# A change to a kernel

A Trainium2 kernel in raw Bass. Each change is traced through the code before it is run; then its result is given, and at the end why.

## The inputs

From the reference program:

~~~python
D_MODEL = 1024
BATCH = 1
SEQ = 256
DEPTH = 1
DEC_BATCH = 8
DEC_SEQ = 1
PAST_LEN = 2048
PAGE_SIZE = 128
HEAD_DIM = 64
N_HEADS = 8
ATTN_W = N_HEADS * HEAD_DIM
N_IDX_HEADS = 8
IDX_DIM = 64
TOPK_MAX = 256
N_MEM = 256
N_MEM_HEADS = 4
MEM_W = N_MEM_HEADS * HEAD_DIM
CONV_W = 256
CONV_K = 3
N_BRANCH = 3
N_GROUPS = 4
EXPERTS_PER_GROUP = 8
N_EXPERTS = N_GROUPS * EXPERTS_PER_GROUP
TOP_E = 2
D_EXPERT = 256
ROPE_THETA = 10000.0
ALPHA = (2.0 * DEPTH) ** 0.25
BETA = (8.0 * DEPTH) ** -0.25
QBLOCK = 32
LN_EPS = 1e-5
NEG = -1e30
SPLIT_SIZES = (CONV_W, CONV_W, CONV_W, ATTN_W, ATTN_W, ATTN_W,
               N_IDX_HEADS * IDX_DIM, IDX_DIM, N_IDX_HEADS, MEM_W, N_BRANCH * D_MODEL)
D_IN = sum(SPLIT_SIZES)
kernel_name = "hybrid_conv_dsa_mem_hiermoe_step"
~~~

The reference program's inputs, by name, type and shape:

~~~text
x_prompt: float32 [1, 256, 1024]
x_sample: float32 [8, 1, 1024]
mem_prompt: float32 [1, 256, 1024]
cache_k: float32 [1, 160, 128, 8, 64]
cache_v: float32 [1, 160, 128, 8, 64]
cache_k_idx: float32 [1, 160, 128, 64]
state_conv: float32 [1, 8, 2, 256]
cache_mem_k: float32 [1, 8, 256, 4, 64]
cache_mem_v: float32 [1, 8, 256, 4, 64]
page_table: int32 [8, 16]
w_in: float32 [1, 1024, 6216]
b_gate: float32 [1, 3072]
conv_w: float32 [1, 3, 256]
w_br_conv: float32 [1, 256, 1024]
w_br_attn: float32 [1, 512, 1024]
w_br_mem: float32 [1, 256, 1024]
w_o: float32 [1, 1024, 1024]
w_mem_k: float32 [1, 1024, 256]
w_mem_v: float32 [1, 1024, 256]
ln1_g: float32 [1, 1024]
ln1_b: float32 [1, 1024]
w_group: float32 [1, 1024, 4]
b_group: float32 [1, 4]
w_expert: float32 [1, 1024, 32]
b_expert: float32 [1, 32]
w_up: float32 [1, 32, 1024, 512]
w_down: float32 [1, 32, 256, 1024]
ln2_g: float32 [1, 1024]
ln2_b: float32 [1, 1024]
~~~

## The kernel

This version passes the check below. Parts that the changes do not touch are left out, as marked.

~~~python
from contextlib import ExitStack
import concourse.bass as bass
import numpy as np
from concourse import mybir
F32 = mybir.dt.float32
I32 = mybir.dt.int32
U32 = mybir.dt.uint32
ALU = mybir.AluOpType
ACT = mybir.ActivationFunctionType
AX = mybir.AxisListType
D = 1024
KT = D // 128
SEQ, NS = 256, 8
# ... lines 14 to 17 left out
NMH = 4
# ... lines 19 to 23 left out
NE, GRP, EPG, DE = 32, 4, 8, 256
CAP = 32
QUADS = NE // 4
ROUNDS = -(-(SEQ + NS) // CAP)
NEG = -1e30
DROPPED = -3e38
ALPHA = 2.0 ** 0.25
EPS = 1e-5
TW = 288
# ... lines 33 to 41 left out
NWS = 8
UPS, WPQ = 4, 6
WIDE = 4096
PAIRS = QUADS // 2
# ... lines 46 to 52 left out
def const_table():
# ... lines 54 to 65 left out
    valid = np.ones((128, 3), np.float32)
    valid[NS:, 2] = 0
    parts = {
# ... lines 69 to 77 left out
        "delta": grp[:, None] == np.arange(8)[None, :],
        "iota": np.broadcast_to(np.arange(128), (128, 128)),
        "slot": np.arange(16)[None, :] * 16 + (p % 16)[:, None],
# ... lines 81 to 88 stand in the diff
    where, at = {}, 0
    for name, a in parts.items():
        where[name] = (at, a.shape[1])
        at += a.shape[1]
    return where, np.concatenate([np.asarray(a, np.float32) for a in parts.values()], 1)
def layer(nc, a, o):
# ... lines 95 to 97 left out
    with ctx:
        def sb(name, words, dt=F32):
            return ctx.enter_context(nc.sbuf_tensor(name, [128, words], dt))
        def sem(name):
            return ctx.enter_context(nc.semaphore(name))
        cst = sb("cst", nconst)
        ring = sb("ring", SLOTS * UNIT)
        proj_t = sb("proj", 3 * G0)
        gate_t = sb("gates", 2 * 3 * D + 768)
# ... lines 107 to 109 left out
        outT_t = work[:, KT * TW + 3 * D:KT * TW + 3 * D + 8 * TW]
# ... lines 111 to 113 left out
        cnt_u = sb("cnt_u", 1, U32)
        bank = [ctx.enter_context(nc.psum_tensor(f"bank{i}", [128, 512], F32)) for i in range(8)]
        def c(name):
            at, w = where[name]
            return cst[:, at:at + w]
        ident = c("ident")
        ones = c("ones")
        proj = proj_t[:, :].rearrange("p (t n) -> p t n", t=3)
# ... lines 122 to 132 left out
        scA, scB = ring[:, A0:A0 + 8192], ring[:, A0 + 8192:A0 + 16384]
# ... lines 134 to 137 left out
        memT = scB[:, 5120:7168].rearrange("p (k n) -> p k n", k=KT)
        Ahi = scB[:, 0:2048].rearrange("p (g s) -> p g s", s=16)
        Alo = scB[:, 2048:4096].rearrange("p (g s) -> p g s", s=16)
# ... lines 141 to 147 stand in the diff
            words[name] = x_t[:, at:at + n]
            at += n
# ... lines 150 to 164 left out
        def mi(words):
            at = used[0]
            used[0] += words
            assert used[0] <= 2600, used[0]
            return misc[:, at:at + words]
# ... lines 170 to 172 left out
        tmp = mi(1024).rearrange("p (t n) -> p t n", t=2)
        small = mi(64)
        stT = mi(32)
# ... lines 176 to 181 stand in the diff
        mv_tok = proj[:, 0:2, CC0:CC0 + 256]
        causal = c("causal").rearrange("p (t n) -> p t n", t=2)
# ... lines 184 to 204 left out
        T_JOBS = [((lambda k: lambda t: memtok[:, t, 128 * k:128 * k + 128])(k), False, [(memT[:, k, :], 0, 256)])
# ... lines 206 to 218 left out
        xres = x_t[:, :].rearrange("p (t n) -> p t n", t=3)
        lng, lnb = proj_t[:, 4096:5120], proj_t[:, 5120:6144]
# ... lines 221 to 227 stand in the diff
        ln2g, ln2b = gate_t[:, 4096:5120], gate_t[:, 5120:6144]
        Ssl = gate_t[:, 6144:6912].rearrange("p (t n) -> p t n", t=3)
        xTe = [work[:, 2304 + 2048 * i:4352 + 2048 * i].rearrange("p (k n) -> p k n", k=KT) for i in range(2)]
        SG = work[:, 6400:7168].rearrange("p (t n) -> p t n", t=3)
# ... lines 232 to 238 left out
        wslot = [wide(2), wide(3), proj_t[:, 0:WIDE], wide(0), wide(1), wide(4), wide(5), proj_t[:, WIDE:2 * WIDE]]
        cst_in, x_in, page_in, kidx_in = sem("cst_in"), sem("x_in"), sem("page_in"), sem("kidx_in")
        id_in, x2_in, xs_in = sem("id_in"), sem("x2_in"), sem("xs_in")
        mem_in, small_in, cmk_in, cmv_in = sem("mem_in"), sem("small_in"), sem("cmk_in"), sem("cmv_in")
        knew_in, kg_in, vg_in, xres_in, ln_in = (sem(n) for n in ("knew_in", "kg_in", "vg_in", "xres_in", "ln_in"))
# ... lines 244 to 248 left out
        st_ps, st_sb, qr_ps, kg_used, xr_ready = (sem(n) for n in ("st_ps", "st_sb", "qr_ps", "kg_used", "xr_ready"))
        rep_ps, rep_sb = sem("rep_ps"), sem("rep_sb")
        kt_ps, kt_sb, ks_ps, ks_sb = sem("kt_ps"), sem("kt_sb"), sem("ks_ps"), sem("ks_sb")
        cnt_sb, cnt_ps = sem("cnt_sb"), sem("cnt_ps")
        comp_in, comp_ps = sem("comp_in"), sem("comp_ps")
        idx_ready = sem("idx_ready")
        tr_ps, tr_sb = sem("tr_ps"), sem("tr_sb")
        is_ps, is_act, is_dve = sem("is_ps"), sem("is_act"), sem("is_dve")
        bias_ready = sem("bias_ready")
        at_s, at_m, at_e, at_p, at_t, at_pt, at_v, at_oe = (sem(n) for n in (
            "at_s", "at_m", "at_e", "at_p", "at_t", "at_pt", "at_v", "at_oe"))
        sa_d, sa_p, sa_a = sem("sa_d"), sem("sa_p"), sem("sa_a")
        br_ps, br_done, att_ready = sem("br_ps"), sem("br_done"), sem("att_ready")
# ... lines 262 to 267 stand in the diff
            "pair_s", "pair_g", "gat_ps", "gat_sb", "gt_ps", "gt_sb"))
        up_th, up_h, ht2_ps, ht2_sb, y_act, y_dve, comb, pad_h = (sem(n) for n in (
            "up_th", "up_h", "ht2_ps", "ht2_sb", "y_act", "y_dve", "comb", "pad_h"))
        used_w, exp_ready, new_zero = sem("used_w"), sem("exp_ready"), sem("new_zero")
        more_s, more_gx, more_xe, more_th, more_h, more_ht, more_hts, more_y, more_c, more_add = (
            sem(n) for n in ("more_s", "more_gx", "more_xe", "more_th", "more_h", "more_ht", "more_hts", "more_y",
                             "more_c", "more_add"))
        dloop, dmid, rnd = sem("dloop"), sem("dmid"), sem("rnd")
        y_ready, out_done = sem("y_ready"), sem("out_done")
        o_v, o_mem, o_conv = sem("o_v"), sem("o_mem"), sem("o_conv")
        dchain, achain = sem("dchain"), sem("achain")
# ... lines 279 to 285 left out
        def unit_loads(n):
            dst = slot(unit_slot(n))
            if n < 2 * MEMC:
                col, w = CHUNKS[n // 2]
                k0 = 4 * (n % 2)
                return [(dst[:, 0:4 * w].rearrange("p (k n) -> p k n", k=4),
                         w_in[128 * k0:128 * (k0 + 4), col:col + w].rearrange("(k p) n -> p k n", p=128))]
            if n < NU_GATE:
                k0 = 4 * (n % 2)
# ... lines 295 to 314 left out
        def _(sp):
# ... lines 316 to 329 left out
            def expert_unit(w, u, e0):
# ... lines 331 to 337 left out
                sp.dma_start(d, s[:, :, at:at + 1024]).then_inc(quad_in[w], 16)
            for n in range(QUADS * WPQ):
                w = n % NWS
                if n == 0:
                    sp.wait_ge(sa_p, SA_VALUES)
# ... lines 343 to 349 stand in the diff
                    sp.wait_ge(used_w, n - NWS + 1)
                expert_unit(w, n % WPQ, 4 * (n // WPQ))
            sp.wait_ge(route_ready, 1)
            most = sp.value_load(cnt_u[0:1, 0:1], min_val=0, max_val=SEQ + NS)
            with sp.If(most > CAP):
                with sp.Fori(0, ROUNDS - 1) as r:
                    with sp.Fori(0, QUADS) as q:
                        for u in range(WPQ):
                            sp.wait_ge(used_w, WPQ * (QUADS * r + q) + (QUADS - 1) * WPQ + u + 1)
                            expert_unit(RING6[u], u, 4 * q)
        @block.tensor
        def _(pe):
            mm = nc.tensor.matmul
            def tr(out, in_, n=128):
                return nc.tensor.transpose(out, in_, ident[0:n, 0:n])
# ... lines 365 to 472 left out
            def turn_job(n):
                src, samples, _ = T_JOBS[n]
# ... lines 475 to 480 left out
                for t in range(2):
                    last = tr(b[:, 128 * t:128 * t + 128], src(t))
# ... lines 483 to 492 stand in the diff
                    mm(bank[2][:, 0:512], c("rep16")[0:NS, :], proj[0:NS, 2, Q0:Q0 + 512], start=True, stop=True)\
# ... lines 494 to 499 left out
            def sample_max(s, heads):
                pe.wait_ge(sa_d, 6 * s + 1)
                tr(bank[7][0:heads, 0:128], mxs[:, 0:heads]).then_inc(sa_p, 1)
# ... lines 503 to 642 left out
            def branch_tile(j):
# ... lines 644 to 650 left out
                k0, nk = ((0, 2), (6, 2), (2, 4))[br]
# ... lines 652 to 695 left out
            wo_first(KT - 1).then_inc(wo_ps, 1)
            for k in range(KT):
                w = wo(k)
                for j in range(4):
# ... lines 700 to 779 stand in the diff
                    m = 128 if t < 2 else NS
                    last = tr(bank[7][:, 128 * t:128 * t + m],
                              SG[0:m, t, 4 * CAP * (q % 2):4 * CAP * (q % 2) + 4 * CAP], m)
# ... lines 783 to 788 left out
            def combine(q):
                pe.wait_ge(y_act, q + 1)
# ... lines 791 to 800 left out
                for j in range(4):
                    last = mm(bank[4][32 * j:32 * j + NS, 0:256], g_[:, 256:264], Ysb[:, 256 * j:256 * j + 256],
                              start=first, stop=end)
                last.then_inc(comb, 1)
# ... lines 805 to 811 stand in the diff
                    pe.wait_ge(quad_in[n % NWS], 16 * (n // NWS) + 16)
                    for dh in range(2):
                        for j in range(4):
# ... lines 815 to 828 stand in the diff
                mid_turn(q)
# ... lines 830 to 833 left out
            def more(it):
# ... lines 835 to 845 left out
                for u in range(UPS):
                    w4 = wslot[RING6[u]].rearrange("p (j r n) -> p j r n", j=4, r=2)
# ... lines 848 to 859 left out
                for f in range(2):
                    w4 = wslot[RING6[UPS + f]].rearrange("p (j d n) -> p j d n", j=4, d=2)
# ... lines 862 to 866 left out
                    last.then_inc(used_w, 1)
                pe.wait_ge(more_y, it + 1)
                n = 0
                for t in range(3):
                    m = 128 if t < 2 else NS
                    for dh in range(2):
                        if n >= 3:
                            pe.wait_ge(more_add, 6 * it + n - 1)
# ... lines 875 to 880 stand in the diff
                    with pe.Fori(0, QUADS) as q:
                        more(QUADS * r + q)
        @block.scalar
        def _(act):
# ... lines 885 to 887 left out
            for p in (1, 3):
                act.wait_ge(xt_ps, p + 1)
                act.activation(xT[:, 2 * p:2 * p + 2, 0:256],
                               bank[XBANK[p]][:, :].rearrange("p (k n) -> p k n", k=2), ACT.Copy).then_inc(xt_sa, 1)
# ... lines 892 to 897 stand in the diff
                                  a["conv_w"][0][:, 128 * cc:128 * cc + 128].rearrange("j p -> p j"))\
                        .then_inc(small_in, 16)
            act.dma_start(memtok, a["mem_prompt"][0].rearrange("(t p) n -> p t n", p=128)).then_inc(mem_in, 16)
            for g in range(16):
# ... lines 902 to 904 left out
                act.activation(kt4[g % 2], bank[7][:, :], ACT.Copy).then_inc(kt_sb, 1)
            for i in range(2):
                act.dma_start(cmem[i].rearrange("p i n -> p (i n)"),
                              a[("cache_mem_k", "cache_mem_v")[i]][0].rearrange("b (l i) h d -> (b l) (i h d)", i=16))\
# ... lines 909 to 914 stand in the diff
                b = bank[TBANK[n % 2]] if n < NTA else bank[2 + n % 2]
                for dst, lo, hi in T_JOBS[n][2]:
                    last = act.activation(dst, b[:, lo:hi], ACT.Copy)
# ... lines 918 to 986 left out
            act.activation(xres[:, 0:2, :], xres[:, 0:2, :], ACT.Copy, scale=ALPHA).then_inc(xr_ready, 1)
            act.activation(xres[0:NS, 2, :], xres[0:NS, 2, :], ACT.Copy, scale=ALPHA).then_inc(xr_ready, 1)
            def std(i, t):
                act.wait_ge(var_ready, i)
                m = 128 if t < 2 else NS
                act.activation(stats[0:m, 40 + t:41 + t], stats[0:m, 36 + t:37 + t], ACT.Sqrt).then_inc(std_ready, 1)
            def h_turned(i, t):
                for half in range(2):
                    act.wait_ge(ht_ps, i + half)
# ... lines 996 to 1028 stand in the diff
                    gathered(q // 2 + 1, q % 2)
                act.wait_ge(ht2_ps, q + 1)
                act.activation(hT2.rearrange("p f n -> p (f n)"), bank[5][:, 0:256], ACT.Copy).then_inc(ht2_sb, 1)
                act.wait_ge(used_w, WPQ * (q + 1))
                act.activation(Ysb[:, 0:512], bank[6][:, :], ACT.Copy).then_inc(y_act, 1)
            def more(it):
# ... lines 1035 to 1038 left out
                act.activation(GT[0], bank[4][:, 0:264], ACT.Copy).then_inc(more_xe, 1)
                act.wait_ge(used_w, WPQ * QUADS + WPQ * it + UPS)
                act.activation(th, bank[2][:, 0:256], ACT.Tanh, scale=0.5).then_inc(more_th, 1)
                act.wait_ge(more_ht, it + 1)
                act.activation(hT2.rearrange("p f n -> p (f n)"), bank[3][:, 0:256], ACT.Copy).then_inc(more_hts, 1)
# ... lines 1044 to 1049 stand in the diff
                    with act.Fori(0, QUADS) as q:
                        more(QUADS * r + q)
            for t in range(3):
                act.wait_ge(var_ready, 4 + t)
                m = 128 if t < 2 else NS
                act.activation(stats[0:m, 40 + t:41 + t], stats[0:m, 36 + t:37 + t], ACT.Sqrt).then_inc(std_ready, 1)
# ... lines 1056 to 1111 left out
        def _(dve):
            V = nc.vector
            counts = {}
            def link(ins, s=dchain):
                counts[s.name] = counts.get(s.name, 0) + 1
                ins.then_inc(s, 1)
                dve.wait_ge(s, counts[s.name])
            def tt(out, x, y, op, s=dchain):
                link(V.tensor_tensor(out, x, y, op), s)
            def ts(out, x, s1, s2=None, op0=ALU.mult, op1=None, s=dchain):
                if op1 is None:
                    link(V.tensor_scalar(out, x, s1, None, op0), s)
                else:
                    link(V.tensor_scalar(out, x, s1, s2, op0, op1), s)
# ... lines 1126 to 1139 left out
            def rope(out, x, m, t, w, buf):
                n = w // HD
                x_, o_, b_ = heads_of(x), heads_of(out), heads_of(buf)
# ... lines 1143 to 1149 left out
            def samples_in(i):
                col, w = CHUNKS[i]
                for j in range(4):
                    ins = V.tensor_copy(proj[0:NS, 2, col + j * w // 4:col + (j + 1) * w // 4],
                                        bank[4 + i % 2][32 * j:32 * j + NS, 0:w // 4])
                return ins
            def evacuate(i):
                dve.wait_ge(unit_used, 2 * i + 2)
                bk = [bank[2 * (i % 2 if i < MEMC else 0) + t] for t in range(2)]
                if i == MEMC:
                    for t in range(2):
                        V.tensor_copy(mv_tok[:, t, :], bk[t][:, 256:512])
                        ins = V.tensor_copy(mk_tok[:, t, :], bk[t][:, 0:256])
# ... lines 1163 to 1333 left out
            for i in range(6):
                ask()
                mem_dot(8 + i)
                if i < 2:
                    mem_dot(14 + i)
# ... lines 1339 to 1345 stand in the diff
            dve.wait_ge(qr_ps, 1)
            link(V.tensor_copy(qrep, bank[2][:, :]))
# ... lines 1348 to 1409 left out
            link(V.tensor_scalar(gt[:, 0:128], c("iota"), small[:, 44:45], None, ALU.add), comp_in)
# ... lines 1411 to 1469 left out
            def head_out(n):
                dve.wait_ge(at_v, n + 2)
                dst = memoT[:, n // 2, 0:256] if n < NMH else attnT[:, (n - NMH) // 2, 0:256]
# ... lines 1473 to 1524 left out
            def ln_stats(x3, t, base):
                m = 128 if t < 2 else NS
                st = stats[0:m, 0:12]
                for i in range(2):
# ... lines 1529 to 1628 stand in the diff
                    link(V.tensor_tensor(s8[:, t], pos8[:, t].unsqueeze(2).broadcast_to([128, 8, CAP]), io8,
                                         ALU.is_equal), pair_s if t == 2 else dchain)
            def gates_of(pair):
                gat8 = gatew[:, :, 8 * pair:8 * pair + 8]
# ... lines 1633 to 1641 stand in the diff
                link(V.scalar_tensor_tensor(hm, th, 1.0, bank[5][:, 0:256], ALU.add, ALU.mult))
                link(V.scalar_tensor_tensor(hmid, hm, 0.5, bank[5][:, 256:512], ALU.mult, ALU.mult), up_h)
                if q % 2 == 1 and q + 1 < QUADS:
                    p = (q + 1) // 2
# ... lines 1646 to 1652 stand in the diff
            for t in range(2):
                dve.wait_ge(comb, QUADS + t)
                for dh in range(2):
                    cs = slice(512 * dh, 512 * dh + 512)
# ... lines 1657 to 1659 left out
            for j in range(4):
                cs = slice(256 * j, 256 * j + 256)
                link(V.scalar_tensor_tensor(y3[0:NS, 2, cs], h3[0:NS, 2, cs], ALPHA, bank[4][32 * j:32 * j + NS, 0:256],
                                            ALU.mult, ALU.add), more_add if j == 3 else dchain)
            def more(it, e0, round_):
                dve.wait_ge(rnd, round_)
                pos4 = posm[:, :, bass.ds(e0, 4)]
# ... lines 1667 to 1673 stand in the diff
                dve.wait_ge(dloop, 5 * it + 3)
                for t in range(3):
                    V.tensor_tensor(g4[:, t], gat4[:, t].unsqueeze(2).broadcast_to([128, 4, CAP]), s4[:, t], ALU.mult)\
# ... lines 1677 to 1727 left out
~~~

## The check

Each version is built for the chip and then run in the instruction-level simulator with its race detector on. The run must end, and the outputs must be finite and agree with the reference within bounds. A version can fail by a data race, a semaphore race, a deadlock, NaN or inf, wrong values, a read of memory that it has not written, or a refusal by the build. The simulator fills memory that was never written with NaN and refuses most reads of bytes that still belong to an earlier tile.

## Change 1, to the kernel above

~~~diff
--- before.py
+++ after.py
@@ -81,8 +81,8 @@
         "last": (p % 16 == 15)[:, None],
         "first": (p % 16 == 0)[:, None],
         "rank4": np.broadcast_to(4 - np.arange(4), (128, 4)),
-        "rank8": np.broadcast_to(8 - np.arange(8), (128, 8)),
-        "valid": valid,
+        "tri8": np.broadcast_to((np.arange(8)[None, :] < np.arange(8)[:, None]).reshape(1, 64), (128, 64)),
+        "most2": 2 * valid,
         "even": (grp % 2 == 0)[:, None],
         "odd": (grp % 2 == 1)[:, None],
     }
@@ -141,7 +141,7 @@
         Ahi4, Alo4 = (x.rearrange("p (c g r) s -> p c g (r s)", c=4, r=2) for x in (Ahi, Alo))
         Kg = scB.rearrange("p (i n) -> p i n", n=AW)
         state = scB[:, 7680:8192]
-        brow = scB[:, 7168:7296]
+        brow, lnrow = scB[:, 7168:7296], scB[:, 7296:7424]
         words = {}
         at = 0
         for name, n in (("kt", 1024), ("weighted", 512), ("ki2", 256), ("QB", 128), ("Wsel", 64)):
@@ -176,6 +176,8 @@
         convw = mi(6)
         wi_s = mi(24)
         stats = mi(64)
+        lnT = mi(16)
+        wsum = mi(72)
         posm = tmp[:, 0, 0:96].rearrange("p (t n) -> p t n", t=3)
         gatew = tmp[:, 0, 96:192].rearrange("p (t n) -> p t n", t=3)
         mk_tok = tmp[:, :, 0:256]
@@ -221,7 +223,11 @@
         wr = proj_t[:, 8192:8192 + KT * 36].rearrange("p (k n) -> p k n", k=KT)
         rb = proj_t[:, 8480:8516]
         lg = proj_t[:, 8516:8624].rearrange("p (t n) -> p t n", t=3)
-        rt = proj_t[:, 8624:8624 + 700]
+        rt = proj_t[:, 8624:8624 + 760]
+        wb_ = rt[:, 400:400 + KT * 36].rearrange("p (k n) -> p k n", k=KT)
+        c1n, c0 = rt[:, 688:724], rt[:, 724:760]
+        ytmp = gate_t[:, 3072:4096]
+        wsp = outT_t[:, 0:384]
         hT = xT
         h3 = gate_t[:, 0:3072].rearrange("p (t n) -> p t n", t=3)
         Ysb = gate_t[:, 3072:4096]
@@ -262,6 +268,8 @@
         m_ready, wo_ps = sem("m_ready"), sem("wo_ps")
         var_ready, std_ready = sem("var_ready"), sem("std_ready")
         h_ready, ht_ps, ht_sb, lg_ps = sem("h_ready"), sem("ht_ps"), sem("ht_sb"), sem("lg_ps")
+        r_ready, c_ready, c_ps, e_ready, cnt2_ps = (sem(n) for n in ("r_ready", "c_ready", "c_ps", "e_ready", "cnt2_ps"))
+        first_s, first_ps, first_sb = sem("first_s"), sem("first_ps"), sem("first_sb")
         mask_ready, pos_ps, route_ready = sem("mask_ready"), sem("pos_ps"), sem("route_ready")
         quad_in = [sem(f"quad_in{i}") for i in range(NWS)]
         pair_s, pair_g, gat_ps, gat_sb, gt_ps, gt_sb = (sem(n) for n in (
@@ -343,7 +351,7 @@
                 if n == 3:
                     sp.wait_ge(br_ps, NT)
                 if n == 5:
-                    sp.wait_ge(wo_ps, 3)
+                    sp.wait_ge(wo_ps, 4)
                 if n == 7:
                     sp.wait_ge(h_ready, 3)
                 if n >= NWS:
@@ -483,10 +491,11 @@
                 if samples:
                     last = tr(b[:, 256:264], src(2), NS)
                 last.then_inc(tr_ps, 1)
-            pe.wait_ge(small_in, 64)
+            pe.wait_ge(small_in, 96)
             for i in range(4):
                 tr(bank[7][:, 256 + 8 * i:264 + 8 * i], state[0:NS, 128 * i:128 * i + 128], NS)
-            tr(bank[7][:, 288:312], brow[0:24, :], 24).then_inc(st_ps, 1)
+            tr(bank[7][:, 288:312], brow[0:24, :], 24)
+            tr(bank[7][:, 312:328], lnrow[0:16, :], 16).then_inc(st_ps, 1)
             for n in range(NTA):
                 if n == 12:
                     pe.wait_ge(proj_free, MEMC)
@@ -700,80 +709,100 @@
                     last = mm(bank[4][32 * j:32 * j + NS, 0:256], mT[k][:, 256:264], w[:, 256 * j:256 * j + 256],
                               start=(k == 0), stop=(k == KT - 1))
             last.then_inc(wo_ps, 1)
-            for dh in range(2):
-                for k in range(KT):
+            def wo_second(dh, k0, k1):
+                for k in range(k0, k1):
                     last = mm(bank[2 + dh][:, :], mT[k][:, 128:256], wo(k)[:, 512 * dh:512 * dh + 512],
                               start=(k == 0), stop=(k == KT - 1))
-            last.then_inc(wo_ps, 1)
-            def h_turn(t):
-                for k in range(KT):
-                    last = tr(bank[5 + k // 4][:, 128 * (k % 4):128 * (k % 4) + 128], h3[:, t, 128 * k:128 * k + 128])
-                    if k % 4 == 3:
-                        last.then_inc(ht_ps, 1)
-            def logits(t):
+                return last
+            def r_turn(t, half):
+                for k in range(4 * half, 4 * half + 4):
+                    last = tr(bank[5 + half][:, 128 * (k % 4):128 * (k % 4) + 128], h3[:, t, 128 * k:128 * k + 128])
+                last.then_inc(ht_ps, 1)
+            def logits(t, out, k0=0, k1=KT):
                 m = 128 if t < 2 else NS
-                for k in range(KT):
-                    last = mm(bank[0][0:m, 36 * t:36 * t + 36], hT[:, k, 128 * t:128 * t + m], wr[:, k, :],
-                              start=(k == 0), stop=(k == KT - 1))
+                for k in range(k0, k1):
+                    last = mm(out[0:m, :], hT[:, k, 128 * t:128 * t + m], wr[:, k, :], start=(k == 0), stop=(k == KT - 1))
                 return last
-            pe.wait_ge(h_ready, 1)
-            h_turn(0)
-            pe.wait_ge(h_ready, 2)
+            pe.wait_ge(r_ready, 1)
+            r_turn(0, 0)
+            r_turn(0, 1)
+            wo_second(0, 0, KT).then_inc(wo_ps, 1)
+            pe.wait_ge(r_ready, 2)
             for k in range(KT):
                 last = tr(bank[7][:, 8 * k:8 * k + 8], h3[0:NS, 2, 128 * k:128 * k + 128], NS)
             last.then_inc(ht_ps, 1)
-            pe.wait_ge(ht_sb, 2)
-            pe.wait_ge(ln_in, 16 * 6)
-            logits(0)
+            pe.wait_ge(c_ready, 1)
+            mm(bank[1][:, 0:72], ones[:, 0:128], wsum, start=True, stop=True).then_inc(c_ps, 1)
             pe.wait_ge(ht_sb, 3)
-            logits(2)
-            pe.wait_ge(h_ready, 3)
-            h_turn(1)
+            logits(0, bank[0][:, 0:36])
+            logits(2, bank[0][:, 72:108]).then_inc(lg_ps, 1)
+            wo_second(1, 0, 4)
+            pe.wait_ge(r_ready, 3)
+            r_turn(1, 0)
+            wo_second(1, 4, KT).then_inc(wo_ps, 1)
+            pe.wait_ge(r_ready, 4)
+            r_turn(1, 1)
+            pe.wait_ge(ht_sb, 4)
+            logits(1, bank[7][:, 128:164], 0, 4)
             pe.wait_ge(ht_sb, 5)
-            logits(1).then_inc(lg_ps, 1)
+            logits(1, bank[7][:, 128:164], 4, KT).then_inc(lg_ps, 1)
             pe.wait_ge(mask_ready, 1)
-            mask = rt[:, 0:96].rearrange("p (t n) -> p t n", t=3)
+            mask = rt[:, 0:96]
+            mm(bank[1][:, 0:96], c("tri"), mask, start=True, stop=False)
+            mm(bank[1][:, 32:96], ones[:, 0:128], mask[:, 0:64], start=False, stop=False)
+            mm(bank[1][:, 64:96], ones[:, 0:128], mask[:, 0:32], start=False, stop=True).then_inc(pos_ps, 1)
             for t in range(3):
-                for s in range(t + 1):
-                    mm(bank[1][:, 32 * t:32 * t + 32], c("tri") if s == t else ones[:, 0:128], mask[:, s, :],
-                       start=(s == 0), stop=(s == t))
-            for s in range(3):
-                last = mm(bank[1][:, 96:128], ones[:, 0:128], mask[:, s, :], start=(s == 0), stop=(s == 2))
-            last.then_inc(pos_ps, 1)
-            pe.wait_ge(route_ready, 1)
+                last = mm(bank[0][:, 0:32], ones[:, 0:128], mask[:, 32 * t:32 * t + 32], start=(t == 0), stop=(t == 2))
+            last.then_inc(cnt2_ps, 1)
+            def first_gather(q, i):
+                if i == 0:
+                    pe.wait_ge(first_s, q + 1)
+                if q == 0 and i == 0:
+                    pe.wait_ge(h_ready, 3)
+                if 4 * q + i >= 2:
+                    pe.wait_ge(first_sb, 4 * q + i - 1)
+                for kk in range(2):
+                    k = 2 * i + kk
+                    for t in range(3):
+                        last = mm(bank[6 + i % 2][:, 128 * kk:128 * kk + 128], h3[:, t, k::KT],
+                                  Ssl[:, t, 128 * q:128 * q + 128], start=(t == 0), stop=(t == 2))
+                last.then_inc(first_ps, 1)
             def gather(pair, half):
-                pe.wait_ge(pair_s, pair + 1)
+                pe.wait_ge(pair_s, pair)
                 for i in range(2):
-                    n = 4 * pair + 2 * half + i
+                    n = 4 * (pair - 1) + 2 * half + i
                     if n >= 2:
                         pe.wait_ge(gat_sb, n - 1)
-                    if pair:
-                        q = 2 * (pair - 1) + half
-                        if i == 0 and q:
-                            pe.wait_ge(y_act, q)
-                        if i == 1:
-                            pe.wait_ge(gt_sb, q + 1)
+                    q = 2 * (pair - 1) + half
+                    if i == 0 and q:
+                        pe.wait_ge(y_act, q)
+                    if i == 1:
+                        pe.wait_ge(gt_sb, q + 1)
                     for kk in range(2):
                         k = 4 * half + 2 * i + kk
                         for t in range(3):
                             last = mm(bank[6 + i][:, PC * kk:PC * kk + PC], h3[:, t, k::KT],
                                       Ssl[:, t, :], start=(t == 0), stop=(t == 2))
                     last.then_inc(gat_ps, 1)
+            def up_unit(q, u):
+                n = WPQ * q + u
+                w4 = wslot[n % NWS].rearrange("p (j r n) -> p j r n", j=4, r=2)
+                pe.wait_ge(quad_in[n % NWS], 16 * (n // NWS) + 16)
+                for r in range(2):
+                    k = 2 * u + r
+                    for j in range(4):
+                        s0 = 4 * CAP * (q % 2) + CAP * j
+                        last = mm(bank[5][32 * j:32 * j + 32, :], xTe[q // 2 % 2][:, k, s0:s0 + CAP], w4[:, j, r, :],
+                                  start=(k == 0), stop=(k == KT - 1))
+                last.then_inc(used_w, 1)
             def up(q):
-                if q:
-                    pe.wait_ge(ht2_sb, q)
-                pe.wait_ge(gat_sb, 4 * (q // 2) + 4)
+                pe.wait_ge(ht2_sb, q)
+                if q == 1:
+                    pe.wait_ge(first_sb, 8)
+                else:
+                    pe.wait_ge(gat_sb, 4 * (q // 2))
                 for u in range(UPS):
-                    n = WPQ * q + u
-                    w4 = wslot[n % NWS].rearrange("p (j r n) -> p j r n", j=4, r=2)
-                    pe.wait_ge(quad_in[n % NWS], 16 * (n // NWS) + 16)
-                    for r in range(2):
-                        k = 2 * u + r
-                        for j in range(4):
-                            s0 = 4 * CAP * (q % 2) + CAP * j
-                            last = mm(bank[5][32 * j:32 * j + 32, :], xTe[q // 2 % 2][:, k, s0:s0 + CAP], w4[:, j, r, :],
-                                      start=(k == 0), stop=(k == KT - 1))
-                    last.then_inc(used_w, 1)
+                    up_unit(q, u)
             def gate_turn(q):
                 pe.wait_ge(pair_g, q // 2 + 1)
                 for t in range(3):
@@ -805,7 +834,7 @@
             def down(q):
                 pe.wait_ge(ht2_sb, q + 1)
                 pe.wait_ge(gt_sb, q + 1)
-                pe.wait_ge(gat_sb, min(4 * PAIRS, 4 + 2 * (q + 1)))
+                pe.wait_ge(gat_sb, min(4 * (PAIRS - 1), 2 * (q + 1)))
                 for f in range(2):
                     n = WPQ * q + UPS + f
                     w4 = wslot[n % NWS].rearrange("p (j d n) -> p j d n", j=4, d=2)
@@ -815,14 +844,21 @@
                             last = mm(bank[6 + dh][32 * j:32 * j + 32, :], hT2[:, f, 32 * j:32 * j + 32],
                                       w4[:, j, dh, :], start=(f == 0), stop=(f == 1))
                     last.then_inc(used_w, 1)
-            gather(0, 0)
-            gather(0, 1)
+            first_gather(0, 0)
+            first_gather(0, 1)
+            for u in range(UPS):
+                pe.wait_ge(first_sb, u + 1)
+                up_unit(0, u)
+                if u < 2:
+                    first_gather(0, u + 2)
+            for i in range(4):
+                first_gather(1, i)
             for q in range(QUADS):
-                up(q)
                 if q:
+                    up(q)
                     pe.wait_ge(y_dve, q)
                 else:
-                    pe.wait_ge(gat_sb, 4)
+                    pe.wait_ge(first_sb, 8)
                 gate_turn(q)
                 if q + 2 < QUADS:
                     gather(q // 2 + 1, q % 2)
@@ -875,6 +911,7 @@
                         mm(bank[(7, 0, 1)[n % 3]][0:m, :], GT[0][:, 128 * t:128 * t + m], Ysb[:, 512 * dh:512 * dh + 512],
                            start=True, stop=True).then_inc(more_c, 1)
                         n += 1
+            pe.wait_ge(route_ready, 1)
             most = pe.value_load(cnt_u[0:1, 0:1], min_val=0, max_val=SEQ + NS)
             with pe.If(most > CAP):
                 with pe.Fori(0, ROUNDS - 1) as r:
@@ -892,6 +929,9 @@
             act.wait_ge(unit_sem(1), UC[1])
             act.dma_start(state[0:NS, :], a["state_conv"][0].rearrange("b r n -> b (r n)")).then_inc(small_in, 16)
             act.dma_start(brow[0:24, :], a["b_gate"][0].rearrange("(c p) -> c p", p=128)).then_inc(small_in, 16)
+            for i in range(2):
+                act.dma_start(lnrow[8 * i:8 * i + 8, :], a[("ln1_g", "ln1_b")[i]][0].rearrange("(k p) -> k p", p=128))\
+                    .then_inc(small_in, 16)
             with nc.allow_non_contiguous_dma(reason="six columns"):
                 for cc in range(2):
                     act.dma_start(convw[:, 3 * cc:3 * cc + 3],
@@ -909,6 +949,7 @@
                     .then_inc((cmk_in, cmv_in)[i], 16)
             act.wait_ge(st_ps, 1)
             act.activation(stT, bank[7][:, 256:288], ACT.Copy)
+            act.activation(lnT, bank[7][:, 312:328], ACT.Copy)
             act.activation(bg, bank[7][:, 288:312], ACT.Copy, scale=0.5).then_inc(st_sb, 1)
             def turned(n):
                 act.wait_ge(tr_ps, n + 1)
@@ -996,33 +1037,36 @@
                     act.activation(hT[:, 4 * half:4 * half + 4, 128 * t:128 * t + 128],
                                    bank[5 + half][:, :].rearrange("p (k n) -> p k n", k=4), ACT.Copy).then_inc(ht_sb, 1)
             std(1, 0)
+            h_turned(1, 0)
             std(2, 2)
-            h_turned(1, 0)
             act.wait_ge(ht_ps, 3)
             act.activation(hT[:, :, 256:264], bank[7][:, 0:64].rearrange("p (k n) -> p k n", k=KT),
                            ACT.Copy).then_inc(ht_sb, 1)
+            h_turned(4, 1)
             std(3, 1)
-            h_turned(4, 1)
-            act.wait_ge(mask_ready, 1)
-            e_ = rt[:, 96:108].rearrange("p (t n) -> p t n", t=3)
-            act.activation(e_, e_, ACT.Exp)
-            e2 = rt[:, 108:111]
-            act.activation(e2, e2, ACT.Exp).then_inc(exp_ready, 1)
-            act.wait_ge(wo_ps, 3)
+            act.wait_ge(e_ready, 1)
+            act.activation(rt[:, 96:132], rt[:, 96:132], ACT.Exp).then_inc(exp_ready, 1)
+            act.wait_ge(wo_ps, 4)
             act.dma_start(ln2g, a["ln2_g"].broadcast_to([128, D])).then_inc(ln2_in, 16)
             act.dma_start(ln2b, a["ln2_b"].broadcast_to([128, D])).then_inc(ln2_in, 16)
-            act.wait_ge(route_ready, 1)
             def gathered(pair, half):
                 for i in range(2):
-                    act.wait_ge(gat_ps, 4 * pair + 2 * half + i + 1)
+                    act.wait_ge(gat_ps, 4 * (pair - 1) + 2 * half + i + 1)
                     k = 4 * half + 2 * i
                     act.activation(xTe[pair % 2][:, k:k + 2, :].rearrange("p k n -> p (k n)"), bank[6 + i][:, :],
                                    ACT.Copy).then_inc(gat_sb, 1)
-            gathered(0, 0)
-            gathered(0, 1)
+            def first_gathered(q, i):
+                act.wait_ge(first_ps, 4 * q + i + 1)
+                act.activation(xTe[0][:, 2 * i:2 * i + 2, 128 * q:128 * q + 128],
+                               bank[6 + i % 2][:, 0:256].rearrange("p (k n) -> p k n", k=2), ACT.Copy).then_inc(first_sb, 1)
+            for i in range(4):
+                first_gathered(0, i)
             for q in range(QUADS):
                 act.wait_ge(used_w, WPQ * q + UPS)
                 act.activation(th, bank[5][:, 0:256], ACT.Tanh, scale=0.5).then_inc(up_th, 1)
+                if q == 0:
+                    for i in range(4):
+                        first_gathered(1, i)
                 act.wait_ge(gt_ps, q + 1)
                 act.activation(GT[q % 2], bank[7][:, 0:264], ACT.Copy).then_inc(gt_sb, 1)
                 if q + 2 < QUADS:
@@ -1044,6 +1088,7 @@
                 act.wait_ge(used_w, WPQ * QUADS + WPQ * it + WPQ)
                 act.activation(Ysb[:, 0:512], bank[5][:, :], ACT.Copy)
                 act.activation(Ysb[:, 512:1024], bank[6][:, :], ACT.Copy).then_inc(more_y, 1)
+            act.wait_ge(route_ready, 1)
             most = act.value_load(cnt_u[0:1, 0:1], min_val=0, max_val=SEQ + NS)
             with act.If(most > CAP):
                 with act.Fori(0, ROUNDS - 1) as r:
@@ -1339,7 +1384,7 @@
                 take()
             link(V.memset(zc[:, :, 0:2], 0.0))
             dve.wait_ge(tr_sb, 18)
-            dve.wait_ge(small_in, 64)
+            dve.wait_ge(small_in, 96)
             dve.wait_ge(st_sb, 1)
             sample_max(NMH, 16, None)
             dve.wait_ge(o_conv, 48)
@@ -1529,100 +1574,131 @@
                     link(V.bn_stats(st[:, 6 * i:6 * i + 6], x3[0:m, t, 512 * i:512 * i + 512]))
                 link(V.bn_aggr(stats[0:m, 44 + 2 * t:46 + 2 * t], st))
                 ts(stats[0:m, 36 + t:37 + t], stats[0:m, 45 + 2 * t:46 + 2 * t], EPS, None, ALU.add, s=var_ready)
-            def ln_finish(x3, t, turn_, lng, lnb, done_sem):
+            def ln_centre(x3, t, lng, out):
                 m = 128 if t < 2 else NS
-                x_ = x3[0:m, t, :]
-                link(V.scalar_tensor_tensor(x_, x_, stats[0:m, 44 + 2 * t:45 + 2 * t], lng[0:m, :],
+                link(V.scalar_tensor_tensor(out[0:m, :], x3[0:m, t, :], stats[0:m, 44 + 2 * t:45 + 2 * t], lng[0:m, :],
                                             ALU.subtract, ALU.mult))
+            def ln_scale(x3, t, turn_, lnb, centred, done_sem):
+                m = 128 if t < 2 else NS
+                link(V.scalar_tensor_tensor(x3[0:m, t, :], centred[0:m, :], stats[0:m, 40 + t:41 + t], lnb[0:m, :],
+                                            ALU.mult, ALU.add), done_sem)
+            def ln_rstd(t, turn_):
+                m = 128 if t < 2 else NS
                 dve.wait_ge(std_ready, turn_)
                 link(V.reciprocal(stats[0:m, 40 + t:41 + t], stats[0:m, 40 + t:41 + t]))
-                link(V.scalar_tensor_tensor(x_, x_, stats[0:m, 40 + t:41 + t], lnb[0:m, :], ALU.mult, ALU.add), done_sem)
-            def residual(t):
-                for dh in range(2):
-                    cs = slice(512 * dh, 512 * dh + 512)
-                    link(V.scalar_tensor_tensor(h3[:, t, cs], bank[2 * t + dh][:, :], 0.5, xres[:, t, cs],
-                                                ALU.mult, ALU.add))
+            def ln_finish(x3, t, turn_, lng, lnb, done_sem):
+                ln_centre(x3, t, lng, x3[:, t, :])
+                ln_rstd(t, turn_)
+                ln_scale(x3, t, turn_, lnb, x3[:, t, :], done_sem)
+            def residual(t, dh, s=dchain):
+                cs = slice(512 * dh, 512 * dh + 512)
+                link(V.scalar_tensor_tensor(h3[:, t, cs], bank[2 * t + dh][:, :], 0.5, xres[:, t, cs],
+                                            ALU.mult, ALU.add), s)
+            def logit(t, src):
+                m = 128 if t < 2 else NS
+                link(V.scalar_tensor_tensor(lg[0:m, t, :], c1n[0:m, :], stats[0:m, 44 + 2 * t:45 + 2 * t], src[0:m, :],
+                                            ALU.mult, ALU.add))
+                link(V.scalar_tensor_tensor(lg[0:m, t, :], lg[0:m, t, :], stats[0:m, 40 + t:41 + t], c0[0:m, :],
+                                            ALU.mult, ALU.add))
             dve.wait_ge(xr_ready, 2)
             dve.wait_ge(ln_in, 16 * 6)
+            link(V.memset(lg.rearrange("p t n -> p (t n)"), 0.0))
+            for src, dst in ((1, wb_), (0, wr)):
+                tt(dst, wr, lnT[:, 8 * src:8 * src + 8].unsqueeze(2).broadcast_to([128, KT, 36]), ALU.mult)
+            link(V.tensor_reduce(wsum[:, 0:36], wr.rearrange("p k n -> p n k"), AX.X, ALU.add))
+            link(V.tensor_reduce(wsum[:, 36:72], wb_.rearrange("p k n -> p n k"), AX.X, ALU.add), c_ready)
             dve.wait_ge(wo_ps, 1)
-            residual(0)
+            residual(0, 0)
+            residual(0, 1, r_ready)
             ln_stats(h3, 0, 0)
-            ln_finish(h3, 0, 1, lng, lnb, h_ready)
+            ln_centre(h3, 0, lng, ytmp)
+            ln_rstd(0, 1)
+            dve.wait_ge(ht_ps, 2)
+            ln_scale(h3, 0, 1, lnb, ytmp, h_ready)
             dve.wait_ge(wo_ps, 2)
             dve.wait_ge(pad_h, 1)
             for j in range(4):
                 cs = slice(256 * j, 256 * j + 256)
                 link(V.scalar_tensor_tensor(h3[0:NS, 2, cs], bank[4][32 * j:32 * j + NS, 0:256], 0.5,
-                                            xres[0:NS, 2, cs], ALU.mult, ALU.add))
+                                            xres[0:NS, 2, cs], ALU.mult, ALU.add), r_ready if j == 3 else dchain)
             ln_stats(h3, 2, 0)
-            ln_finish(h3, 2, 2, lng, lnb, h_ready)
-            dve.wait_ge(wo_ps, 3)
-            residual(1)
-            ln_stats(h3, 1, 0)
-            ln_finish(h3, 1, 3, lng, lnb, h_ready)
-            link(V.memset(lg.rearrange("p t n -> p (t n)"), 0.0))
+            ln_centre(h3, 2, lng, ytmp)
+            ln_rstd(2, 2)
+            dve.wait_ge(ht_ps, 3)
+            ln_scale(h3, 2, 2, lnb, ytmp, h_ready)
+            dve.wait_ge(c_ps, 1)
+            ts(c1n, bank[1][:, 0:36], -1.0)
+            tt(c0, bank[1][:, 36:72], rb, ALU.add)
             dve.wait_ge(lg_ps, 1)
-            for t in range(3):
-                m = 128 if t < 2 else NS
-                tt(lg[0:m, t, :], bank[0][0:m, 36 * t:36 * t + 36], rb[0:m, :], ALU.add)
+            logit(0, bank[0][:, 0:36])
+            logit(2, bank[0][:, 72:108])
+            for dh in range(2):
+                dve.wait_ge(wo_ps, 3 + dh)
+                residual(1, dh, r_ready)
+                link(V.bn_stats(stats[:, 6 * dh:6 * dh + 6], h3[:, 1, 512 * dh:512 * dh + 512]))
+            link(V.bn_aggr(stats[:, 46:48], stats[:, 0:12]))
+            ts(stats[:, 37:38], stats[:, 47:48], EPS, None, ALU.add, s=var_ready)
+            ln_centre(h3, 1, lng, ytmp)
+            ln_rstd(1, 3)
+            dve.wait_ge(lg_ps, 2)
+            logit(1, bank[7][:, 128:164])
             mask = rt[:, 0:96].rearrange("p (t g e) -> p t g e", t=3, g=GRP)
             eg = rt[:, 96:108].rearrange("p (t n) -> p t n", t=3)
-            e2 = rt[:, 108:111]
-            m3 = rt[:, 112:115]
-            oh4 = rt[:, 116:128].rearrange("p (t n) -> p t n", t=3)
-            les = rt[:, 128:152].rearrange("p (t n) -> p t n", t=3)
-            t8 = rt[:, 152:176].rearrange("p (t n) -> p t n", t=3)
-            oh1 = rt[:, 176:200].rearrange("p (t n) -> p t n", t=3)
-            oh2 = rt[:, 200:224].rearrange("p (t n) -> p t n", t=3)
-            m1, m2, w3 = rt[:, 224:227], rt[:, 228:231], rt[:, 232:235]
-            t12 = rt[:, 236:248].rearrange("p (t n) -> p t n", t=3)
-            t96 = rt[:, 256:352].rearrange("p (t g e) -> p t g e", t=3, g=GRP)
+            e8 = rt[:, 108:132].rearrange("p (t n) -> p t n", t=3)
+            m3, m1, w3 = rt[:, 132:135], rt[:, 136:139], rt[:, 140:143]
+            oh4 = rt[:, 144:156].rearrange("p (t n) -> p t n", t=3)
+            les = rt[:, 156:180].rearrange("p (t n) -> p t n", t=3)
+            pick = rt[:, 180:204].rearrange("p (t n) -> p t n", t=3)
+            rank = rt[:, 204:228].rearrange("p (t n) -> p t n", t=3)
+            t12 = rt[:, 228:240].rearrange("p (t n) -> p t n", t=3)
+            tge = rt[:, 240:336].rearrange("p (t e g) -> p t e g", t=3, g=GRP)
+            more8, same8 = (wsp[:, 192 * i:192 * i + 192].rearrange("p (t i j) -> p t i j", t=3, i=8) for i in range(2))
             def b3(x, n):
                 return x.unsqueeze(2).broadcast_to([128, 3, n])
-            def one_hot(out, x, mx, n, rank, t_):
-                link(V.tensor_reduce(mx, x, AX.X, ALU.max))
-                tt(t_, x, b3(mx, n), ALU.is_equal)
-                tt(t_, t_, c(rank).unsqueeze(1).broadcast_to([128, 3, n]), ALU.mult)
-                link(V.tensor_reduce(w3, t_, AX.X, ALU.max))
-                tt(out, t_, b3(w3, n), ALU.is_equal)
             lgg = lg[:, :, 0:4]
-            one_hot(oh4, lgg, m3, 4, "rank4", t12)
+            link(V.tensor_reduce(m3, lgg, AX.X, ALU.max))
+            tt(t12, lgg, b3(m3, 4), ALU.is_equal)
+            tt(t12, t12, c("rank4").unsqueeze(1).broadcast_to([128, 3, 4]), ALU.mult)
+            link(V.tensor_reduce(w3, t12, AX.X, ALU.max))
+            tt(oh4, t12, b3(w3, 4), ALU.is_equal)
+            tt(tge, lg[:, :, 4:36].rearrange("p t (g e) -> p t e g", g=GRP),
+               oh4.unsqueeze(2).broadcast_to([128, 3, 8, 4]), ALU.mult)
+            link(V.tensor_reduce(les, tge, AX.X, ALU.add))
+            other8 = les.unsqueeze(2).broadcast_to([128, 3, 8, 8])
+            this8 = les.unsqueeze(3).broadcast_to([128, 3, 8, 8])
+            V.tensor_tensor(more8, other8, this8, ALU.is_gt)
+            tt(same8, other8, this8, ALU.is_equal)
+            tt(same8, same8, c("tri8").rearrange("p (i j) -> p i j", i=8).unsqueeze(1).broadcast_to([128, 3, 8, 8]),
+               ALU.mult)
+            tt(more8, more8, same8, ALU.add)
+            link(V.tensor_reduce(rank, more8, AX.X, ALU.add))
+            tt(pick, rank, b3(c("most2"), 8), ALU.is_lt)
+            tt(mask, pick.unsqueeze(2).broadcast_to([128, 3, GRP, 8]), oh4.unsqueeze(3).broadcast_to([128, 3, GRP, 8]),
+               ALU.mult, mask_ready)
             tt(eg, lgg, b3(m3, 4), ALU.subtract)
-            link(V.memset(les.rearrange("p t n -> p (t n)"), 0.0))
-            for g in range(GRP):
-                tt(t8, lg[:, :, 4 + 8 * g:12 + 8 * g], oh4[:, :, g:g + 1].broadcast_to([128, 3, 8]), ALU.mult)
-                tt(les, les, t8, ALU.add)
-            one_hot(oh1, les, m1, 8, "rank8", t8)
-            ts(t8, oh1, NEG)
-            tt(les, les, t8, ALU.add)
-            one_hot(oh2, les, m2, 8, "rank8", t8)
-            tt(e2, m2, m1, ALU.subtract)
-            tt(t8, oh1, oh2, ALU.add)
-            tt(oh4, oh4, b3(c("valid"), 4), ALU.mult)
-            for g in range(GRP):
-                ins = V.tensor_tensor(mask[:, :, g, :], t8, oh4[:, :, g:g + 1].broadcast_to([128, 3, 8]), ALU.mult)
-            link(ins, mask_ready)
+            link(V.tensor_reduce(m1, les, AX.X, ALU.max))
+            tt(e8, les, b3(m1, 8), ALU.subtract, e_ready)
+            ln_scale(h3, 1, 3, lnb, ytmp, h_ready)
+            dve.wait_ge(pos_ps, 1)
+            link(V.scalar_tensor_tensor(posm.rearrange("p t n -> p (t n)"), bank[1][:, 0:96], 1.0, rt[:, 0:96],
+                                        ALU.add, ALU.mult))
+            s8 = Ssl.rearrange("p t (e s) -> p t e s", e=8)
+            g8 = SG.rearrange("p t (e s) -> p t e s", e=8)
+            io8 = c("iota")[:, 1:CAP + 1].unsqueeze(1).broadcast_to([128, 8, CAP])
+            for q in range(2):
+                link(V.tensor_tensor(s8[:, :, 4 * q:4 * q + 4, :],
+                                     posm[:, :, 4 * q:4 * q + 4].unsqueeze(3).broadcast_to([128, 3, 4, CAP]),
+                                     io8[:, 0:4, :].unsqueeze(1).broadcast_to([128, 3, 4, CAP]), ALU.is_equal), first_s)
             dve.wait_ge(exp_ready, 1)
             link(V.tensor_reduce(w3, eg, AX.X, ALU.add))
-            ts(m3, e2, 1.0, None, ALU.add)
-            tt(w3, w3, m3, ALU.mult)
+            tt(e8, e8, pick, ALU.mult)
+            link(V.tensor_reduce(m1, e8, AX.X, ALU.add))
+            ts(m1, m1, 0.5, None, ALU.max)
+            tt(w3, w3, m1, ALU.mult)
             link(V.reciprocal(w3, w3))
-            tt(oh2, oh2, b3(e2, 8), ALU.mult)
-            tt(oh1, oh1, oh2, ALU.add)
-            tt(oh1, oh1, b3(w3, 8), ALU.mult)
-            gw4 = gatew.rearrange("p t (g e) -> p t g e", g=GRP)
-            for g in range(GRP):
-                link(V.tensor_tensor(gw4[:, :, g, :], oh1, oh4[:, :, g:g + 1].broadcast_to([128, 3, 8]), ALU.mult))
-            dve.wait_ge(pos_ps, 1)
-            mk3 = rt[:, 0:96].rearrange("p (t n) -> p t n", t=3)
-            ts(posm.rearrange("p t n -> p (t n)"), bank[1][:, 0:96], 1.0e4, None, ALU.add)
-            tt(posm, posm, mk3, ALU.mult)
-            ts(posm, posm, -1.0e4, None, ALU.add)
-            link(V.tensor_reduce(m1[:, 0:1], bank[1][:, 96:128], AX.X, ALU.max))
-            link(V.tensor_copy(cnt_u[:, :], m1[:, 0:1]), route_ready)
-            s8 = Ssl.rearrange("p t (e s) -> p t e s", e=8)
-            g8 = SG.rearrange("p t (e s) -> p t e s", e=8)
-            io8 = c("iota")[:, 0:CAP].unsqueeze(1).broadcast_to([128, 8, CAP])
+            tt(e8, e8, b3(w3, 8), ALU.mult)
+            tt(gatew.rearrange("p t (g e) -> p t g e", g=GRP), e8.unsqueeze(2).broadcast_to([128, 3, GRP, 8]),
+               oh4.unsqueeze(3).broadcast_to([128, 3, GRP, 8]), ALU.mult)
             def slots_of(pair):
                 pos8 = posm[:, :, 8 * pair:8 * pair + 8]
                 for t in range(3):
@@ -1633,9 +1709,11 @@
                 for t in range(3):
                     link(V.tensor_tensor(g8[:, t], gat8[:, t].unsqueeze(2).broadcast_to([128, 8, CAP]), s8[:, t],
                                          ALU.mult), pair_g if t == 2 else dchain)
-            slots_of(0)
             gates_of(0)
-            dve.wait_ge(gat_ps, 4)
+            dve.wait_ge(cnt2_ps, 1)
+            link(V.tensor_reduce(m1[:, 0:1], bank[0][:, 0:32], AX.X, ALU.max))
+            link(V.tensor_copy(cnt_u[:, :], m1[:, 0:1]), route_ready)
+            dve.wait_ge(first_ps, 8)
             slots_of(1)
             for q in range(QUADS):
                 dve.wait_ge(up_th, q + 1)
@@ -1646,7 +1724,7 @@
                     dve.wait_ge(gt_ps, 2 * p)
                     gates_of(p)
                     if p + 1 < PAIRS:
-                        dve.wait_ge(gat_ps, 4 * p + 4)
+                        dve.wait_ge(gat_ps, 4 * p)
                         slots_of(p + 1)
                 dve.wait_ge(used_w, WPQ * (q + 1))
                 link(V.tensor_copy(Ysb[:, 512:1024], bank[7][:, :]), y_dve)
@@ -1667,7 +1745,7 @@
                 gat4 = gatew[:, :, bass.ds(e0, 4)]
                 s4 = Ssl[:, :, 0:128].rearrange("p t (j s) -> p t j s", j=4)
                 g4 = SG[:, :, 0:128].rearrange("p t (j s) -> p t j s", j=4)
-                io_ = c("iota")[:, 0:CAP].unsqueeze(1).broadcast_to([128, 4, CAP])
+                io_ = c("iota")[:, 1:CAP + 1].unsqueeze(1).broadcast_to([128, 4, CAP])
                 for t in range(3):
                     V.tensor_tensor(s4[:, t], pos4[:, t].unsqueeze(2).broadcast_to([128, 4, CAP]), io_, ALU.is_equal)\
                         .then_inc(dloop, 1)
~~~

### Trace

1. Hunks in order.
- Constants: `rank8`, `valid` become `tri8` (64 columns), `most2` (3).
- `lnrow` = scB 7296:7424. `lnT` mi(16), `wsum` mi(72).
- `rt` grows to 760 words, with `wb_`, `c1n`, `c0`. `ytmp` = gate_t 3072:4096, `wsp` = outT_t 0:384.
- Eight new semaphores.
- SP waits `wo_ps` 4.
- PE: ln1 rows transposed into bank 7; wo second half split; transposes of the raw residual; factored logits; positions in bank 1, counts in bank 0; first gathers per quad; the `route_ready` wait moved.
- ACT: two more DMAs on `small_in`, copy to `lnT`, one Exp, `first_gathered`.
- DVE: LN split, routing by rank, 1-based `posm`, iota 1:33.

2. Loads. `small_in` receives state 16, brow 16, two convw 32, two lnrow 32: total 96, and both printed waits become 96, so only completion of all six passes. `lnrow[8i+k, p]` holds element 128k+p; `tr(bank[7][:, 312:328], lnrow[0:16, :], 16)` gives `lnT[p, 8i+k]`, inside one bank (328 < 512). ACT copies `lnT` before `bg`, whose increment is `st_sb`; the ACT queue is strict FIFO and DVE waits `st_sb` 1. Other users of scB 7296:7424 stand in lines left out. The misc total cannot be formed.

3. Space in proj_t. rt ends at 8624+760 = 9384. The columns before the gates sum to 768+1536+512+64+8+256 = 3144, and 3*3144 = 9432 if G0 is that sum. Inside rt the temporaries run to 336, then `wb_` 400:688, `c1n` 688:724, `c0` 724:760, with no overlap.

4. LN algebra. `wb_` is formed from raw `wr` first, then `wr` is scaled by the gain. `wsum` sums over k and the ones matmul sums over partitions. `logit` computes (S - mean*G)*rstd + (B+rb), with mean column 44+2t and rstd column 40+t; that equals the old logit. PE's `wait_ge(c_ready, 1)` orders it after DVE's scaled `wr`, and DVE waits `ln_in` first, so dropping PE's own `ln_in` wait loses nothing.

5. Does the bank 1 constants matmul hit a bank still being read? `c_ready` fires before residual(0). PE, however, has passed `r_ready` 1 (residual(0,1), last reader of bank 1) and 2. Closed. Bank 0 for logits(0) is free by the same wait. The logits for samples use partitions 0:8, columns 72:108, after group 0 has ended, so its cleared bits matter to nobody.

6. Transposes. `ht_ps` counts: tile 0 gives 1, 2; samples 3; tile 1 gives 4, 5. ACT order is std(1,0), h_turned(1,0), std(2,2), samples, h_turned(4,1), std(3,1). `ln_centre` writes `ytmp`, not h3; h3 is overwritten only after `ht_ps` 2, after 3, and for tile 1 after `lg_ps` 2. Banks 5 and 6 are reused for tile 1 after PE's `ht_sb` 3. Old ACT reads of those banks precede `xr_ready`, which DVE awaited before `r_ready` 1.

7. Deadlock around tile 1? PE does logits, `lg_ps` 1, wo_second(1,0,4), then waits `r_ready` 3. DVE, after logit(0) and logit(2), needs only `wo_ps` 3, already given by wo_second(0), and residual(1,0) gives 3. PE then gives `ht_ps` 4 and `wo_ps` 4, DVE gives `r_ready` 4, PE gives `ht_ps` 5, ACT gives `ht_sb` 5 and then std 3. DVE's `ln_rstd(1,3)` and `lg_ps` 2 are met. No cycle. Whether mT shares bytes with hT, now written during wo_second, lies in lines left out.

8. ytmp and wsp. residual(0) already overwrote the front of gate_t at `wo_ps` 1. ytmp is last read before `h_ready` 3, while ACT writes Ysb after six used units, after PE's `h_ready` 3. wsp is work 5376:5760, inside xTe[1] (4352:6400), first written by gathered(1,0) after `pair_s` 1, later on DVE than the ranks.

9. Routing. `tri8[i,j]` is j<i; `more8` is les[j]>les[i]. rank counts greater ones plus earlier ties, and rank<2 picks two; `most2` is 0 on pad rows, so pick is 0 there. lg is zeroed first, so pad rows are finite. `more8` is written without a wait, but two linked DVE ops, each followed by a wait on its own increment, stand between it and its reader. Operands such as [128,3,8,8] have three free dims, and the Trainium skill describes tensor_tensor as having three 3-D patterns, the partition count being carried separately. Gates: exp(les-m1)*pick / (sum_eg*sum_pick), floored at 0.5 for pad rows while real rows have at least 1; equal to the old gate.

10. Positions. Columns 0:32 get tri*m0; 32:64 tri*m1+ones*m0; 64:96 tri*m2+ones*m1+ones*m0. No matmul on columns 0:32 has stop; the Trainium skill's PSUM page gives last_mm no effect on hardware. Then (pos+1)*mask matches iota 1:33, unselected 0 never matches, and the `more` iota is shifted too. A round shift of 32 would leave unselected entries negative.

11. First gathers. Banks 6, 7 alternate; n=4q+i waits `first_sb` n-1, so n=2 waits copy 0 and n=4 waits copy 2. Bank 7's logits were read before `mask_ready`. up_unit(0,u) waits u+1 copies. first_gather(1,2) needs `first_sb` 5, which ACT gives after tanh at `used_w` 4, already issued by up_unit(0,3). Progress holds.

12. Later counts. gather(1,0) waits `pair_s` 1; slots_of(1) waits `first_ps` 8, so Ssl is no longer read. gather(1,0) n=0,1; bank 6 is free by `first_sb` 8, bank 7 by `gt_sb` 1. down(0) waits `gat_sb` 2, down(5) to down(7) 12, the total of three pairs. up(2) waits 4, up(4) 8, up(6) 12. DVE at p=1 waits `gat_ps` 4, at p=2 8. All are attainable.

13. Is the count in bank 0 overwritten by combine before DVE reads it, now that PE's early `route_ready` wait is gone? DVE reads it before `up_h` 1; mid_turn, down(0) and y_act 1 follow that, and combine waits `y_act`. Closed. cnt_u loads on PE, ACT and SP each still follow `route_ready`. th is now written while DVE may still compute gates; its address is in lines left out, so nothing printed shows a clash.

14. Weighing. No printed line breaks an order, a count or the arithmetic. The riskiest access is the raw residual transposed while LN rewrites h3, closed by `dve.wait_ge(ht_ps, 2)` and its fellows; next the bank 0 count, closed through `up_h`. Residual risk lies in unseen aliases (hT, th, scB). The forecast is a pass.

Verdict before the run: it passes the check (chance of passing: 81 in 100).

### Result

The version passed the check. It also gave the right result on a Trainium2 chip.

## Why change 1 passed

A near version produced NaN or inf:

~~~text
NonfiniteError: proj has 960 nonfinite elements, 31.25%
~~~

From that version to this one:

~~~diff
--- before.py
+++ after.py
@@ -769,5 +769,5 @@
                 last.then_inc(first_ps, 1)
             def gather(pair, half):
-                pe.wait_ge(pair_s, pair + 1)
+                pe.wait_ge(pair_s, pair)
                 for i in range(2):
                     n = 4 * (pair - 1) + 2 * half + i
@@ -1694,4 +1694,5 @@
             tt(e8, e8, pick, ALU.mult)
             link(V.tensor_reduce(m1, e8, AX.X, ALU.add))
+            ts(m1, m1, 0.5, None, ALU.max)
             tt(w3, w3, m1, ALU.mult)
             link(V.reciprocal(w3, w3))
~~~

The decode tile (`t = 2`) has 8 real rows and 120 pad rows. `most2` is `2 * valid`, so it is 0 on the pad rows. There `tt(pick, rank, b3(c("most2"), 8), ALU.is_lt)` gives 0 for all eight experts, and `tt(e8, e8, pick, ALU.mult)` zeroes the row.

The old code kept a denominator of at least one there, because it applied `valid` to `oh4` separately. The new code sums the picked exponentials, so the pad-row sum is 0.

Without `ts(m1, m1, 0.5, None, ALU.max)` the product in `w3` is 0, and `link(V.reciprocal(w3, w3))` meets a zero. Then `tt(e8, e8, b3(w3, 8), ALU.mult)` multiplies 0 by a non-finite value.

The message's count fits: 120 rows times 8 experts is 960, and `e8` holds 128*3*8 = 3072 elements, so 31.25%. The operand `b3(w3, 8)` has the same shape, so an infinite `w3` read through it gives the same count. `rt` is a slice of `proj_t`, whose tensor is named `proj`.

With the floor, pad rows divide by a finite number and their gates stay 0. Real rows keep the top expert, whose exponential is exp(0) = 1, so a floor of 0.5 changes nothing. The deciding rule, that the reciprocal of a zero sum is not finite, is arithmetic on the printed code, and the message's count agrees with it. The other line that differs, the `pair_s` wait in `gather`, acts only after these DVE lines and cannot make this fault.

The trace in hindsight. The forecast was right. Step 9 decided it: "pick is 0 there", and the sum is "floored at 0.5 for pad rows while real rows have at least 1". That names the protecting line, though step 14 ranked the transposed residual as the riskiest access instead. Steps 2, 3, 7 and 13 left aliases to left-out lines: the scB users, G0, mT against hT, and the address of `th`. The pass and the correct chip result leave no sign of a fault from them, but do not show those addresses.

To carry over. When a rewrite moves a validity mask from the numerator into a sum that is later inverted, compute that sum for the padding rows and find the line that keeps it above zero.
